# A change to a kernel

A Trainium2 kernel in raw Bass. Each change is traced through the code before it is run; then its result is given, and at the end why.

## The inputs

From the reference program:

~~~python
D_MODEL = 1024
BATCH = 1
SEQ = 256
DEPTH = 2
N_MIXERS = 3
D_PLE = 256
NORM_EPS = 1e-6
Q_BLOCK = 128
NEG_INF = -1e30
MLA_HEADS = 16
MLA_Q_RANK = 384
MLA_KV_RANK = 256
MLA_NOPE = 64
MLA_ROPE = 32
MLA_V = 64
ROPE_THETA = 10000.0
DIL_PATTERNS = ((128, 1), (512, 4), (2048, 16))
DIL_GROUPS = len(DIL_PATTERNS)
DIL_HEADS = 16
DIL_HEAD_DIM = 64
REL_BUCKETS = 32
REL_MAX_DIST = 2048
FOX_HEADS = 16
FOX_HEAD_DIM = 64
D_FF = -(-8 * D_MODEL // (3 * 256)) * 256
HEAD_DIM = 64
N_MIX_HEADS = D_MODEL // HEAD_DIM
CONV_WIDTH = D_MODEL // 4
CONV_GROUPS = CONV_WIDTH // HEAD_DIM
RET_HEADS = (N_MIX_HEADS - CONV_GROUPS) // 2
MOBA_HEADS = N_MIX_HEADS - CONV_GROUPS - RET_HEADS
RET_WIDTH = RET_HEADS * HEAD_DIM
MOBA_WIDTH = MOBA_HEADS * HEAD_DIM
IN_COLS = 4 * RET_WIDTH + 3 * MOBA_WIDTH + 3 * CONV_WIDTH
CONV_K = 3
RET_CHUNK = 128
MOBA_BLOCK = 256
MOBA_TOPK = 3
MOBA_Q_CHUNK = 16
REL_MAX_DIST_2 = 128
ROPE_BASE = 10000.0
DN_ALPHA = (2.0 * DEPTH) ** 0.25
def setup_inputs(seed=0):
    out = dict(first_inputs(seed))
    for name, value in second_inputs(seed + 1).items():
        if name != "x":
            out[name + "_2"] = value
    return out
def setup_inputs(seed=0):
    import zlib
    import numpy as np
    out = dict(_drawn_inputs(seed))
    spreads = {}
    factors = {'rel_bias_2': 4.709}
    for name, (base, spread) in spreads.items():
        noise = np.random.default_rng([zlib.crc32(name.encode()), seed]).standard_normal(out[name].shape)
        drawn = base * np.exp(spread * noise) if base else spread * noise
        out[name] = jnp.asarray(drawn.astype(out[name].dtype))
    for name, factor in factors.items():
        out[name] = (out[name] * factor).astype(out[name].dtype)
    return out
~~~

## The kernel

This version passes the check below. Parts that the changes do not touch are left out, as marked.

~~~python
from contextlib import ExitStack, contextmanager
import math
import numpy as np
import concourse.bass as bass
from concourse import mybir
F32 = mybir.dt.float32
F32R = mybir.dt.float32r
I32 = mybir.dt.int32
BF16 = mybir.dt.bfloat16
ALU = mybir.AluOpType
ACT = mybir.ActivationFunctionType
AX = mybir.AxisListType
P = 128
SEQ = 256
TB = SEQ // P
D = 1024
KT = D // P
D_FF = 2816
FT = D_FF // P
BANK = 512
W = 2048
SLOTS = 3
MLA_Q, MLA_KV, NOPE, ROPE, MLA_V = 384, 256, 64, 32, 64
# ... lines 24 to 26 left out
MLA_STEPS = 16 // MLA_GROUP
DIL = ((128, 1), (512, 4), (2048, 16))
NG = len(DIL)
PAIRS = 8
HD = 64
RH = 6
# ... lines 33 to 41 left out
PROJ_N, FFN_OUT_N = KT // 2, FT // 2
# ... lines 43 to 60 left out
C_DIL = C_TAIL0 + TAIL1
# ... lines 62 to 64 left out
FIRST = (C_TAIL0, C_TAIL1, C_L2 + len(MIX2_WIDTHS), C_L3 + len(MIX2_WIDTHS))
C_WO = FIRST
C_IN = tuple(c + PROJ_N for c in FIRST)
C_OUT = tuple(c + FT for c in C_IN)
C_GATE = tuple(c + FFN_OUT_N for c in C_OUT[:2])
C_PROJ = tuple(c + PROJ_N for c in C_GATE)
C_MIX = (C_MLA_A, C_DIL, C_L2, C_L3)
TURN_TILES = (8, 5, 8, 8, 8, 8, 8, 8, 3, 8, 8, 3, 8)
# ... lines 73 to 89 stand in the diff
    return {"wo": lambda: C_WO[l] + PROJ_N, "out": lambda: C_OUT[l] + FFN_OUT_N, "proj": lambda: C_PROJ[l] + 1}[name]() - 1
def rows_of(t):
    return TB * (t - T_FFN0)
def build(nc, x, pT, positions, inv_freq, gain_fm, shift_fm, gain_rows, onehot, rel_table, rel_table_2, causal, decay,
# ... lines 94 to 98 left out
    with ctx:
        def sb(name, shape, dt=F32, at=ctx):
            return at.enter_context(nc.sbuf_tensor(name, shape, dt))
# ... lines 102 to 107 left out
        t1 = sb("t1", [P, TB, D])
        xt_hi = sb("xt_hi", [P, KT, SEQ], F32R)
        xt_lo = sb("xt_lo", [P, KT, SEQ], F32R)
        ot_hi = sb("ot_hi", [P, KT, SEQ], F32R)
        ot_lo = sb("ot_lo", [P, KT, SEQ], F32R)
# ... lines 113 to 115 left out
        ident = sb("ident", [P, P])
        mask = sb("mask", [P, CAUSAL_W])
        gains = sb("gains", [P, len(GAINED + SHIFTED), KT])
# ... lines 119 to 132 left out
        rstd = sb("rstd", [P, 2 * RH])
# ... lines 134 to 141 left out
        with ExitStack() as part:
            ht_hi = sb("ht_hi", [P, FT, SEQ], F32R, part)
            ht_lo = sb("ht_lo", [P, FT, SEQ], F32R, part)
            rb_ffn = sb("rb_ffn", [P, SEQ], F32, part)
# ... lines 146 to 162 left out
        with ExitStack() as part:
# ... lines 164 to 168 left out
            rb_dil = sb("rb_dil", [P, SEQ], F32, part)
# ... lines 170 to 181 left out
        psum = ctx.enter_context(nc.psum_tensor("psum", [P, 8, BANK], F32))
# ... lines 183 to 188 left out
        staging = (gate, conv)
        unused = [s[:, :, :].rearrange("p a t -> p (a t)").bitcast(BF16)[:, 0:D] for s in staging]
        def table_of(tab, turns, t, kt):
            return tab[:, turns.index(t), kt:kt + 1]
# ... lines 193 to 195 left out
        chunk_used = sem("chunk_used")
# ... lines 197 to 211 left out
        rows_ready = sem("rows_ready")
# ... lines 213 to 217 left out
        turned = sem("turned")
        turned_hi = sem("turned_hi")
        xt_ready = sem("xt_ready")
# ... lines 221 to 245 left out
        ot_ready = sem("ot_ready")
# ... lines 247 to 256 left out
        d_ready = sem("d_ready")
# ... lines 258 to 283 left out
        def _(sp):
            def load_x(tb):
                sp.dma_start(h[:, tb, :], x[tb * P:(tb + 1) * P, :]).then_inc(x_in[tb], 16)
            def stream(name, at, u, i, per, first):
# ... lines 288 to 292 left out
                src = weights[name][first, :, off:off + width]
# ... lines 294 to 330 left out
        def _(pool):
# ... lines 332 to 349 left out
            for slot in range(2):
                pool.wait_ge(g_in[slot], 16 * 6)
            nc.gpsimd.tensor_tensor(t1[:, 0, :], t1[:, 0, :], gbuf[:, 0, :], ALU.mult).then_inc(pool_step, 1)
            pool.wait_ge(pool_step, 1)
            nc.gpsimd.tensor_tensor(h[:, 0, :], t1[:, 0, :], gbuf[:, 1, :], ALU.add).then_inc(out0_ready, 1)
        @block.tensor
        def _(pe):
            def mm(dst, lhsT, rhs, start, stop):
                return nc.tensor.matmul(dst, lhsT, rhs, start=start, stop=stop)
            def split_x(dst, x_hi, x_lo, hi, lo, start, stop):
                mm(dst, x_hi, hi, start, False)
                mm(dst, x_hi, lo, False, False)
                return mm(dst, x_lo, hi, False, stop)
            def split_w(dst, hi, lo, x_hi, x_lo, start, stop):
                mm(dst, hi, x_hi, start, False)
                mm(dst, hi, x_lo, False, False)
                return mm(dst, lo, x_hi, False, stop)
            def chunk(c, cols, more=0):
                pe.wait_ge(lo_split, c + 1 + more)
                s = c % SLOTS
# ... lines 370 to 395 stand in the diff
            def wide_chunk(c, m, n, lhs, at, y=False, down=False):
                hi, lo = chunk(c + m, D)
                for tb in range(TB):
                    ins = wide_block(tb, m, hi, lo, n, lhs, at, down)
                    if y and m == n - 1 and tb == 0:
                        ins.then_inc(y0_ready, 1)
                ins.then_inc(chunk_used, 1)
            def wide_block(tb, m, hi, lo, n, lhs, at, down):
                tok = slice(tb * P, (tb + 1) * P)
                dst = [psum[:, at[tb] + nb, :] for nb in range(2)]
                col = [slice(nb * BANK, (nb + 1) * BANK) for nb in range(2)]
                for j in range(2):
                    start, stop = m + j == 0, m == n - 1 and j == 1
                    kt = 2 * (n - 1 - m if down else m) + j
                    a_hi, a_lo = lhs[0][:, kt, tok], lhs[1][:, kt, tok]
                    for nb in range(2):
                        mm(dst[nb], a_hi, hi[:, j, col[nb]], start, False)
                    for nb in range(2):
                        mm(dst[nb], a_hi, lo[:, j, col[nb]], False, False)
# ... lines 415 to 457 stand in the diff
                        pair(SLOTS + u, i)
                for u in range(full * SLOTS, FT):
                    pair(u, 0)
                for m in range(FFN_OUT_N - 2):
                    pe.wait_ge(hidden_ready, l * FT + 2 * m + 2)
# ... lines 463 to 477 stand in the diff
                wide_chunk(C_PROJ[l], 0, 1, (p_hi[:, l], p_lo[:, l]), (4, 6), True)
                pe.wait_ge(sig_ready, TB * (l + 1))
            pe.wait_ge(ident_in, 16)
            turn(T_MLA, h, lambda tb: pe.wait_ge(x_in[tb], 16))
# ... lines 482 to 484 left out
            rows_product(2, MLA_A - BANK, range(KT), xt,
                         [psum[:, 1, 0:MLA_A - BANK], psum[:, 3, 0:MLA_A - BANK]], True, True)
            turn(T_MLA_C, a_rows, lambda tb: pe.wait_ge(a_copied, TB))
            gq, gk = MLA_GROUP * MLA_HD, MLA_GROUP * NOPE
            def mla_gemm(at, more=0, t=None):
# ... lines 490 to 496 stand in the diff
            def mla_turn(step):
                pe.wait_ge(roped, step + 1)
                pe.wait_ge(heads_copied, step + 1)
                for n, qk in enumerate((q_rows, k_rows)):
                    for hh in range(MLA_GROUP):
                        for tb in range(TB):
                            bank, off = 3 + 2 * n + hh // 2, (hh % 2) * SEQ + tb * P
# ... lines 504 to 542 left out
            with pe.Fori(0, MLA_STEPS - 2) as i:
# ... lines 544 to 547 left out
                mla_sum(i + 1, lambda: pe.wait_ge(ot_ready, i + 1))
            last = MLA_STEPS - 1
            mla_scores(last)
            for m in range(2):
# ... lines 552 to 571 stand in the diff
                kts = (range(0, 3), range(3, 6), range(6, 8))[n]
                rows_product(C_DIL + 6 * pair0 + 3 + n, 3 * P, kts, xt, [psum[:, 3, 0:3 * P], psum[:, 4, 0:3 * P]],
                             n == 0, n == 2, 6 * more)
            def d_scores(pair, par, hh):
                if hh == 0:
                    pe.wait_ge(dqk_copied, NG * (pair + 1))
                else:
                    pe.wait_ge(d_pt, 2 * pair + 1)
                rows = slice(64 * hh, 64 * hh + 64)
                for g in range(NG):
                    q, k = dqk[rows, par, g, 0, :], dqk[rows, par, g, 1, :]
                    mm(psum[:, 5, g * P:(g + 1) * P], q[:, 0:P], k[:, 0:P], True, True)
                    ins = mm(flat[:, 6 * BANK + g * SEQ:6 * BANK + (g + 1) * SEQ], q[:, P:SEQ], k[:, :], True, True)
                ins.then_inc(d_scored, 1)
# ... lines 586 to 591 left out
            def d_values_sum(pair, par, first=False):
                pe.wait_ge(d_pt, 2 * pair + 2)
                pe.wait_ge(d_copied, pair + 1)
                if not first:
                    pe.wait_ge(d_ready, pair)
# ... lines 597 to 607 left out
            def d_step(i0, par, more, first=False):
# ... lines 609 to 613 left out
                d_scores(pair, par, 1)
                d_tiles(2, i0 + 1, more)
                d_turn(pair, 1)
                d_values(0, i0 + 1, more)
# ... lines 618 to 627 stand in the diff
            with pe.Fori(0, PAIRS // 2 - 1) as i:
                for u in range(2):
                    d_step(1 + u, 1 - u, 2 * i)
            last = PAIRS - 1
            d_scores(last, 1, 0)
            pe.wait_ge(d_ready, 2)
# ... lines 634 to 662 stand in the diff
                for b, kts in enumerate((range(0, 3), range(3, 6), range(6, 8))):
                    rows_product(c + 9 + b, RW, kts, xt, [psum[:, 2, 0:RW], psum[:, 3, 0:RW]], b == 0, b == 2)
# ... lines 665 to 714 left out
                turn(t, t1, block_ready(t))
                pe.wait_ge(cv_copied, 3 * n + 3)
                pe.wait_ge(cv_ready, n + 1)
                wo(l, 0)
# ... lines 719 to 726 stand in the diff
                s = c % SLOTS
                act.wait_ge(landed[s], 16 * (c // SLOTS + 1) + 16 * turns)
                if c >= SLOTS:
                    act.wait_ge(chunk_used, c - SLOTS + 1 + more)
                width = HI_WIDTHS[c]
                nc.scalar.activation(w_hi[:, s, 0:width], raw[:, s, 0:width], ACT.Copy).then_inc(hi_split, 1)
# ... lines 733 to 758 stand in the diff
                for tb in range(TB):
                    if tb == 0:
                        act.wait_ge(y0_ready, YS.index(y) + 1)
                    else:
                        if between is not None:
                            between()
# ... lines 765 to 775 stand in the diff
                func = ACT.Silu if l < 2 else ACT.Gelu
                def tile(u, i):
                    ahead(C_IN[l] + u, SLOTS * i, i)
                    act.wait_ge(conv_ready, l * FT + u + 1 + SLOTS * i)
                    nc.scalar.activation(gate[:, u % SLOTS, :], conv[:, u % SLOTS, :], func).then_inc(gate_ready, 1)
                full = FT // SLOTS
                with act.Fori(0, full) as i:
                    for u in range(SLOTS):
                        tile(u, i)
                for u in range(full * SLOTS, FT):
                    tile(u, 0)
                if l >= 2:
                    load_norm(2 * (l - 2) + 1)
                for m in range(FFN_OUT_N - 1):
                    ahead(C_OUT[l] + m)
                last = lambda: ahead(C_OUT[l] + FFN_OUT_N - 1)
                if l < 2:
                    squares_y(("out", l), last)
                else:
                    last()
            def load_norm(count):
                act.wait_ge(h_rows, count)
                for slot in range(2):
                    load_gain(4 + 2 * count + slot, slot)
            def ple(l, t):
                turn_hi(t, xt_hi)
                for m in range(PROJ_N):
                    ahead(C_GATE[l] + m)
                act.wait_ge(chunk_used, C_PROJ[l])
                for tb in range(TB):
                    nc.scalar.activation(t1[:, tb, :], flat[:, 2 * tb * BANK:(2 * tb + 2) * BANK],
                                         ACT.Sigmoid).then_inc(sig_ready, 1)
                ahead(C_PROJ[l])
# ... lines 809 to 878 left out
            def mla_out(step):
                act.wait_ge(o_summed, step + 1)
                nc.scalar.activation(ot_hi[:, bass.ds(2 * step, 2), :].rearrange("p j t -> p (j t)"), psum[:, 7, :],
                                     ACT.Copy).then_inc(o_hi, 1)
# ... lines 883 to 906 left out
            last = MLA_STEPS - 1
            ahead(C_WO[0])
            mla_exp(last)
            ahead(C_WO[0] + 1)
# ... lines 911 to 921 stand in the diff
            ple(0, T_PLE0)
            load_gain(3, 1)
            turn_hi_rms(T_DIL)
            def load_dbias(pair, slot):
                of_head = bias_tiles[0:NG * 16, :, :].rearrange("(g r) q k -> r q g k", g=NG)
                for hh in range(2):
                    src = of_head[pair * 2 + hh]
                    act.dma_start(dbias[:, slot, hh, 0:3 * P].rearrange("p (g k) -> p g k", g=NG),
                                  src[:, :, P:]).then_inc(dbias_in[slot], 16)
                    act.dma_start(dbias[:, slot, hh, 3 * P:].rearrange("p (g k) -> p g k", g=NG),
                                  src).then_inc(dbias_in[slot], 16)
            def d_chunk(u, pair0, more, turns):
                ahead(C_DIL + 6 * pair0 + u, 6 * more, turns)
            def d_copy(par, pair0, more):
                act.wait_ge(chunk_used, C_DIL + 6 * pair0 + 6 + 6 * more)
# ... lines 937 to 945 left out
            def d_pcopy(pair, hh):
                act.wait_ge(d_turned, 2 * pair + hh + 1)
                nc.scalar.activation(probT1[:, hh].rearrange("p j q -> p (j q)"),
                                     flat[:, 5 * BANK:5 * BANK + 9 * P], ACT.Copy).then_inc(d_pt, 1)
            def d_out(pair):
                act.wait_ge(d_summed, pair + 1)
                nc.scalar.activation(ot_hi[:, bass.ds(pair, 1), :].rearrange("p j t -> p (j t)"), psum[:, 2, 0:SEQ],
                                     ACT.Copy).then_inc(d_hi, 1)
# ... lines 954 to 978 left out
            last = PAIRS - 1
            d_exp(last, 0)
            ahead(C_WO[1])
# ... lines 982 to 992 stand in the diff
            ple(1, T_PLE1)
            load_gain(5, 1)
            for l in (2, 3):
                n = l - 2
                c = C_MIX[l]
                act.wait_ge(rows_ready, rows_of((T_MIX2, T_MIX3)[n]) + TB)
                m_src = bias_tiles[NG * 16:, :, :].rearrange("h q k -> q h k")
                act.dma_start(mbias[:, :, near], m_src[:, :, P:2 * P]).then_inc(mbias_in, 16)
                act.dma_start(mbias[:, :, far], m_src).then_inc(mbias_in, 16)
                act.dma_start(dec[:, :, :], decay).then_inc(dec_in, 16)
                turn_hi((T_MIX2, T_MIX3)[n], xt_hi)
                for b in range(3):
                    ahead(c + 2 * b)
                    ahead(c + 2 * b + 1)
                    act.wait_ge(chunk_used, c + 2 * b + 2)
                    src = psum[:, 2 * (b % 2):2 * (b % 2) + 2, :]
# ... lines 1009 to 1014 left out
                for b in range(3):
                    ahead(c + 6 + b)
                    act.wait_ge(chunk_used, c + 7 + b)
# ... lines 1018 to 1021 left out
                act.wait_ge(chunk_used, c + 12)
                nc.scalar.activation(mvr[:, :, :, :].rearrange("p b h d -> p b (h d)"), psum[:, 2:4, 0:RW],
                                     ACT.Copy).then_inc(mv_copied, 1)
                act.wait_ge(ret_turned, n + 1)
                nc.scalar.activation(rqk[:, :, :].rearrange("p f t -> p (f t)"), flat[:, 0:RH * SEQ],
                                     ACT.Copy).then_inc(rqk_ready, 1)
# ... lines 1028 to 1056 left out
        def _(dve):
            v = nc.vector
            steps = [0, None, 0]
            def step(ins):
                steps[0] += 1
                ins.then_inc(dve_step, 1)
                dve.wait_ge(dve_step, steps[0] if steps[1] is None else steps[0] + steps[1] * steps[2])
            @contextmanager
            def loop(n, per):
                begin = steps[0]
# ... lines 1067 to 1101 left out
            squares = [0]
            def sums_ready():
                squares[0] += 1
                dve.wait_ge(squared, squares[0])
            def rms_r():
# ... lines 1107 to 1144 stand in the diff
                        v.tensor_tensor(conv[:, u % SLOTS, :], bank[:, 0:SEQ], rb_ffn[:, :], ALU.mult).then_inc(conv_ready, 1)
                    else:
                        cw = [fconv[:, l - 2, j, k:k + 1] if i is None else fconv[:, l - 2, bass.ds(j, 1), k:k + 1].rearrange("p a k -> p (a k)")
# ... lines 1148 to 1154 left out
                    hi = ht_hi[:, j, :] if i is None else ht_hi[:, bass.ds(j, 1), :].rearrange("p a t -> p (a t)")
                    lo = ht_lo[:, j, :] if i is None else ht_lo[:, bass.ds(j, 1), :].rearrange("p a t -> p (a t)")
# ... lines 1157 to 1163 left out
                    v.tensor_tensor(lo, hid, hi.bitcast(F32), ALU.subtract).then_inc(hidden_ready, 1)
                full = FT // SLOTS
                with loop(full, SLOTS * (3 if l < 2 else 4)) as i:
                    for u in range(SLOTS):
# ... lines 1168 to 1175 stand in the diff
                        dve.wait_ge(y0_ready, YS.index(("proj", l)) + 1)
                    else:
# ... lines 1178 to 1184 stand in the diff
                    else:
                        dve.wait_ge(chunk_used, y_chunk(*y) + 1)
                    step(v.scalar_tensor_tensor(t1[:, tb, :], h[:, tb, :], ALPHA, y_rows(y, tb), ALU.mult, ALU.add))
# ... lines 1188 to 1193 stand in the diff
                    if last and tb == 0:
                        ins.then_inc(h_rows, 1)
                    elif last:
                        step(ins)
# ... lines 1198 to 1203 stand in the diff
            def norm_loaded(load):
                for slot in range(2):
                    dve.wait_ge(g_in[slot], 16 * load)
            def norm_after_turn(count):
# ... lines 1208 to 1211 left out
                dve.wait_ge(h_rows, count)
# ... lines 1213 to 1249 left out
            half = ROPE // 2
# ... lines 1251 to 1281 left out
            def mla_out(at):
                dve.wait_ge(o_hi, at + 1)
                v.tensor_tensor(ot_lo[:, bass.ds(2 * at, 2), :].rearrange("p j t -> p (j t)"), psum[:, 7, :],
                                ot_hi[:, bass.ds(2 * at, 2), :].rearrange("p j t -> p (j t)").bitcast(F32),
                                ALU.subtract).then_inc(ot_ready, 1)
# ... lines 1287 to 1295 left out
            mla_step(0)
            with loop(MLA_STEPS - 2, 5) as i:
# ... lines 1298 to 1313 stand in the diff
                                rb_dil[:, :].unsqueeze(1).to_broadcast([P, 2, SEQ]), ALU.mult).then_inc(dqk_copied, 1)
            def d_step(pair, par, loads, ahead=True):
# ... lines 1316 to 1334 left out
                v.tensor_tensor(ot_lo[:, sl, :].rearrange("p j t -> p (j t)"), psum[:, 2, 0:SEQ],
                                ot_hi[:, sl, :].rearrange("p j t -> p (j t)").bitcast(F32), ALU.subtract).then_inc(d_ready, 1)
            for u in range(NG):
                d_qk(u, 0, 0)
            d_step(0, 0, 1)
            with loop(PAIRS // 2 - 1, 2 * 2 * 4) as i:
# ... lines 1341 to 1358 stand in the diff
                    qk = ret[:, :, part * RW:(part + 1) * RW].rearrange("p b (h d) -> p b h d", d=HD)
                    shape = [P, TB, RH, HD // 2]
# ... lines 1361 to 1414 left out
                for tb in range(TB):
                    v.tensor_tensor(rows[:, tb], rows[:, tb], ret[:, tb, 3 * RW:], ALU.mult).then_inc(rows_ready, 1)
                dve.wait_ge(cv_copied, 3 * n + 3)
                step(v.tensor_tensor(acc, acc, cv[:, 2], ALU.mult))
                step(v.tensor_copy(ot_hi[:, 6:8, :], acc))
                v.tensor_tensor(ot_lo[:, 6:8, :], acc, ot_hi[:, 6:8, :].bitcast(F32), ALU.subtract).then_inc(cv_ready, 1)
                dve.wait_ge(m_hi, n + 1)
# ... lines 1422 to 1436 stand in the diff
    if (c - C_MLA) % 3 < 2:
        HI_WIDTHS[c] = W
# ... lines 1439 to 1477 left out
def pad(chunk, width=W):
# ... lines 1479 to 1481 left out
def wide(w):
    return [tile(w, range(k, k + 2), slice(0, D)) for k in range(0, w.shape[0] // P, 2)]
def paired(w, n, left, right, step=P):
# ... lines 1485 to 1507 left out
        at = lambda g, kind: (3 * g + kind) * D + i * P
# ... lines 1509 to 1556 left out
~~~

## The check

Each version is built for the chip and then run in the instruction-level simulator with its race detector on. The run must end, and the outputs must be finite and agree with the reference within bounds. A version can fail by a data race, a semaphore race, a deadlock, NaN or inf, wrong values, a read of memory that it has not written, or a refusal by the build. The simulator fills memory that was never written with NaN and refuses most reads of bytes that still belong to an earlier tile.

## Change 1, to the kernel above

~~~diff
--- before.py
+++ after.py
@@ -73,17 +73,24 @@
 (T_MLA, T_MLA_C, T_FFN0, T_PLE0, T_DIL, T_FFN1, T_PLE1,
  T_MIX2, T_RET2, T_FFN2, T_MIX3, T_RET3, T_FFN3) = range(len(TURN_TILES))
 T_FFN = (T_FFN0, T_FFN1, T_FFN2, T_FFN3)
-TURN_BANKS = tuple((n + 1) // 2 for n in TURN_TILES)
+TURN_HALVES = tuple((n + 3) // 4 for n in TURN_TILES)
+TURN_BANKS = tuple(TB * n for n in TURN_HALVES)
 BANKS_BEFORE = tuple(sum(TURN_BANKS[:t]) for t in range(len(TURN_TILES)))
-TURN_AT = {T_MLA_C: (0, 1, 2), T_FFN0: (7, 0, 1, 2), T_DIL: (0, 1, 2, 3), T_FFN1: (5, 6, 7, 2), T_MIX2: (0, 1, 2, 3),
+TURN_AT = {T_MLA_C: (0, 1, 2, 3), T_PLE0: (2, 3, 4, 5), T_FFN0: (7, 0, 1, 2), T_DIL: (0, 1, 2, 3), T_FFN1: (5, 6, 7, 2), T_MIX2: (0, 1, 2, 3),
            T_RET2: (6, 7), T_RET3: (6, 7)}
-Y_AT = {("wo", 0): (3, 5), ("wo", 1): (0, 3)}
+Y_AT = {("wo", 0): (3, 5), ("wo", 1): (0, 3), ("out", 0): (0, 6)}
+FFN_AT = (3, 5, 4, 4)
+R_AT = {T_FFN0: 7, T_DIL: 7, T_FFN1: 0}
 BIAS_AT = (0, 1, 2, 7)
 GAINED = (T_MLA, T_MLA_C, T_FFN0, T_DIL, T_FFN1)
 SHIFTED = (T_FFN2, T_MIX3, T_FFN3)
 YS = (("wo", 0), ("out", 0), ("proj", 0), ("wo", 1), ("out", 1), ("proj", 1), ("wo", 2), ("out", 2), ("wo", 3), ("out", 3))
 def turn_at(t):
     return TURN_AT.get(t, (4, 5, 6, 7))
+def turn_parts(t, tb):
+    for k in range(TURN_HALVES[t]):
+        b = tb * TURN_HALVES[t] + k
+        yield b, turn_at(t)[b], range(4 * k, min(4 * k + 4, TURN_TILES[t]))
 def y_at(name, l):
     return Y_AT.get((name, l), (0, 2))
 def y_chunk(name, l):
@@ -370,26 +377,42 @@
                 n = W // cols
                 return (w_hi[:, s, 0:n * cols].rearrange("p (k n) -> p k n", n=cols),
                         w_lo[:, s, 0:n * cols].rearrange("p (k n) -> p k n", n=cols))
-            def arrive(t, kt):
-                if t is not None and kt % 2 == 0:
-                    pe.wait_ge(xt_ready, BANKS_BEFORE[t] + kt // 2 + 1)
+            def arrive(t, tb, kt):
+                if t is not None and kt % 4 == 0:
+                    pe.wait_ge(xt_ready, BANKS_BEFORE[t] + tb * TURN_HALVES[t] + kt // 4 + 1)
             def rows_product(c, cols, kts, lhs, banks, first, last, more=0, t=None):
                 hi, lo = chunk(c, cols, more)
                 for tb in range(TB):
                     tok = slice(tb * P, (tb + 1) * P)
                     for j, kt in enumerate(kts):
-                        if tb == 0:
-                            arrive(t, kt)
+                        arrive(t, tb, kt)
                         ins = split_x(banks[tb], lhs[0][:, kt, tok], lhs[1][:, kt, tok], hi[:, j, :], lo[:, j, :],
                                       first and j == 0, last and j == len(kts) - 1)
                 ins.then_inc(chunk_used, 1)
-            def tiles_product(c, bank, more=0, t=None):
+            def tiles_block(bank, hi, lo, tb, t=None):
+                tok = slice(tb * P, (tb + 1) * P)
+                for half in range(2):
+                    f = slice(half * P, (half + 1) * P)
+                    for kt in range(KT):
+                        if half == 0:
+                            arrive(t, tb, kt)
+                        ins = split_w(psum[:, bank, half * SEQ + tb * P:half * SEQ + (tb + 1) * P], hi[:, kt, f], lo[:, kt, f],
+                                      xt_hi[:, kt, tok], xt_lo[:, kt, tok], kt == 0, kt == KT - 1)
+                return ins
+            def begin(t, src, ready, c, cols, part):
+                turn_block(t, src, ready, 0)
+                first = chunk(c, cols)
+                part(0, *first, 0)
+                turn_block(t, src, ready, 1)
+                second = chunk(c + 1, cols)
+                part(1, *second, 0)
+                part(0, *first, 1).then_inc(chunk_used, 1)
+                part(1, *second, 1).then_inc(chunk_used, 1)
+            def tiles_product(c, bank, more=0):
                 hi, lo = chunk(c, 2 * P, more)
                 for half in range(2):
                     f = slice(half * P, (half + 1) * P)
                     for kt in range(KT):
-                        if half == 0:
-                            arrive(t, kt)
                         ins = split_w(psum[:, bank, half * SEQ:(half + 1) * SEQ], hi[:, kt, f], lo[:, kt, f],
                                       xt_hi[:, kt, :], xt_lo[:, kt, :], kt == 0, kt == KT - 1)
                 ins.then_inc(chunk_used, 1)
@@ -415,43 +438,45 @@
                     for nb in range(2):
                         ins = mm(dst[nb], a_lo, hi[:, j, col[nb]], False, stop)
                 return ins
-            def wide_end(c, n, lhs, at, down=False):
+            def wide_end(c, n, lhs, at, down=False, ready=lambda k: None):
                 parts = []
                 for m in (n - 2, n - 1):
                     hi, lo = chunk(c + m, D)
+                    ready(m - (n - 2))
                     parts.append((m, hi, lo))
                     ins = wide_block(0, m, hi, lo, n, lhs, at, down)
                 ins.then_inc(y0_ready, 1)
                 for m, hi, lo in parts:
                     wide_block(1, m, hi, lo, n, lhs, at, down).then_inc(chunk_used, 1)
+            def turn_block(t, src, ready, tb):
+                ready(tb)
+                for b, bank, kts in turn_parts(t, tb):
+                    for n, kt in enumerate(kts):
+                        ins = nc.tensor.transpose(psum[:, bank, n * P:(n + 1) * P], src[:, tb, kt * P:(kt + 1) * P], ident[:, :])
+                    ins.then_inc(turned, 1)
             def turn(t, src, ready):
                 for tb in range(TB):
-                    ready(tb)
-                    for kt in range(TURN_TILES[t]):
-                        at = (kt % 2) * SEQ + tb * P
-                        ins = nc.tensor.transpose(psum[:, turn_at(t)[kt // 2], at:at + P],
-                                                  src[:, tb, kt * P:(kt + 1) * P], ident[:, :])
-                        if tb == TB - 1 and (kt % 2 == 1 or kt == TURN_TILES[t] - 1):
-                            ins.then_inc(turned, 1)
+                    turn_block(t, src, ready, tb)
             def block_ready(t):
                 return lambda tb: pe.wait_ge(rows_ready, rows_of(t) + tb + 1)
-            def turn_r(count):
+            def turn_r(count, t):
                 pe.wait_ge(r_ready, count)
                 for tb in range(TB):
-                    ins = mm(psum[:, 7, tb * P:(tb + 1) * P], rstd[:, tb:tb + 1].to_broadcast([P, P]), ident[:, :], True, True)
+                    ins = mm(psum[:, R_AT[t], tb * P:(tb + 1) * P], rstd[:, tb:tb + 1].to_broadcast([P, P]), ident[:, :], True, True)
                 ins.then_inc(r_turned, 1)
             xt = (xt_hi, xt_lo)
             def ffn(l):
-                def pair(u, i, t=None):
+                def pair(u, i):
                     j = u
                     if u >= SLOTS:
                         pe.wait_ge(hidden_ready, l * FT + j - SLOTS + 1 + SLOTS * i)
-                    tiles_product(C_IN[l] + u, 4 + u % SLOTS, SLOTS * i, t)
-                pair(0, 0, T_FFN[l])
+                    tiles_product(C_IN[l] + u, FFN_AT[l] + u % SLOTS, SLOTS * i)
+                t = T_FFN[l]
+                begin(t, t1 if l >= 2 else h, block_ready(t), C_IN[l], 2 * P,
+                      lambda k, hi, lo, tb: tiles_block(FFN_AT[l] + k, hi, lo, tb, t if k == 0 else None))
                 if l < 2:
-                    turn_r((2, 4)[l])
-                for u in range(1, SLOTS):
-                    pair(u, 0)
+                    turn_r((2, 4)[l], t)
+                pair(2, 0)
                 full = FT // SLOTS
                 with pe.Fori(0, full - 1) as i:
                     for u in range(SLOTS):
@@ -463,15 +488,17 @@
                     wide_chunk(C_OUT[l], m, FFN_OUT_N, (ht_hi, ht_lo), y_at("out", l))
                 pe.wait_ge(hidden_ready, l * FT + FT)
                 wide_end(C_OUT[l], FFN_OUT_N, (ht_hi, ht_lo), y_at("out", l))
+            def wo_end(l, ready):
+                wide_end(C_WO[l], PROJ_N, (ot_hi, ot_lo), y_at("wo", l), l >= 2, ready)
             def wo(l, m):
                 wide_chunk(C_WO[l], m, PROJ_N, (ot_hi, ot_lo), y_at("wo", l), True, l >= 2)
-            def tail(l):
-                turn(T_FFN[l], t1 if l >= 2 else h, block_ready(T_FFN[l]))
-                ffn(l)
             def ple(l, t):
-                turn(t, h, block_ready(t))
-                for m in range(PROJ_N):
-                    arrive(t, 2 * m)
+                def gate_part(m, hi, lo, tb):
+                    arrive(t, tb, 0)
+                    return wide_block(tb, m, hi, lo, PROJ_N, xt, (0, 2), False)
+                begin(t, h, block_ready(t), C_GATE[l], D, gate_part)
+                for m in range(2, PROJ_N):
+                    arrive(t, 1, 4)
                     wide_chunk(C_GATE[l], m, PROJ_N, xt, (0, 2))
                 if l == 0:
                     pe.wait_ge(p_ready, 1)
@@ -490,7 +517,7 @@
                 c = C_MLA + 3 * at
                 rows_product(c, gq, range(3), xt, [psum[:, 3, 0:gq], psum[:, 4, 0:gq]], True, True, more, t)
                 if t is not None:
-                    arrive(t, 4)
+                    arrive(t, 1, 4)
                 kv = (xt_hi[:, 3:5, :], xt_lo[:, 3:5, :])
                 rows_product(c + 1, gk, range(2), kv, [psum[:, 5, 0:gk], psum[:, 5, gk:2 * gk]], True, True, more)
                 rows_product(c + 2, gk, range(2), kv, [psum[:, 6, 0:gk], psum[:, 6, gk:2 * gk]], True, True, more)
@@ -552,20 +579,16 @@
                 pe.wait_ge(ot_ready, m + 1)
                 wo(0, m)
             mla_probs(last)
-            pe.wait_ge(ot_ready, last)
-            wo(0, 2)
             mla_sum(last, lambda: None)
-            pe.wait_ge(ot_ready, last + 1)
-            wo(0, 3)
-            tail(0)
+            wo_end(0, lambda k: pe.wait_ge(ot_ready, last + k))
+            ffn(0)
             ple(0, T_PLE0)
-            turn(T_DIL, h, block_ready(T_DIL))
-            def d_tiles(u, pair0, more, first=False, t=None):
+            def d_tiles(u, pair0, more, first=False):
                 if u == 2:
                     pe.wait_ge(dqk_copied, NG * (pair0 + more) + 1)
                 elif not first:
                     pe.wait_ge(dqk_copied, NG * (pair0 + more))
-                tiles_product(C_DIL + 6 * pair0 + u, u % 2, 6 * more, t)
+                tiles_product(C_DIL + 6 * pair0 + u, u % 2, 6 * more)
             def d_values(n, pair0, more, first=False):
                 if n == 0 and not first:
                     pe.wait_ge(d_copied, pair0 + more)
@@ -618,10 +641,10 @@
                 d_values_sum(pair, par, first)
                 d_values(1, i0 + 1, more)
                 d_values(2, i0 + 1, more)
-            d_tiles(0, 0, 0, True, T_DIL)
-            turn_r(3)
-            for u in range(1, NG):
-                d_tiles(u, 0, 0, True)
+            begin(T_DIL, h, block_ready(T_DIL), C_DIL, 2 * P,
+                  lambda k, hi, lo, tb: tiles_block(k, hi, lo, tb, T_DIL if k == 0 else None))
+            turn_r(3, T_DIL)
+            d_tiles(2, 0, 0, True)
             for n in range(3):
                 d_values(n, 0, 0, True)
             d_step(0, 0, 0, True)
@@ -634,29 +657,33 @@
             pe.wait_ge(d_copied, PAIRS)
             wo(1, 0)
             d_turn(last, 0)
+            d_scores(last, 1, 1)
             pe.wait_ge(d_ready, 4)
             wo(1, 1)
-            d_scores(last, 1, 1)
-            pe.wait_ge(d_ready, 6)
-            wo(1, 2)
             d_turn(last, 1)
             d_values_sum(last, 1)
-            pe.wait_ge(d_ready, 8)
-            wo(1, 3)
-            tail(1)
+            wo_end(1, lambda k: pe.wait_ge(d_ready, 6 + 2 * k))
+            ffn(1)
             ple(1, T_PLE1)
             for l in (2, 3):
                 n = l - 2
                 c = C_MIX[l]
                 t = (T_MIX2, T_MIX3)[n]
-                turn(t, (h, t1)[n], block_ready(t))
-                for b in range(3):
+                def mix_part(half, hi, lo, tb):
+                    arrive(t, tb, 4 * half)
+                    tok = slice(tb * P, (tb + 1) * P)
+                    for j in range(4):
+                        kt = 4 * half + j
+                        ins = split_x(psum[:, tb, :], xt_hi[:, kt, tok], xt_lo[:, kt, tok], hi[:, j, :], lo[:, j, :],
+                                      kt == 0, kt == KT - 1)
+                    return ins
+                begin(t, (h, t1)[n], block_ready(t), c, BANK, mix_part)
+                for b in range(1, 3):
                     if b == 2:
                         pe.wait_ge(ret_copied, 3 * n + 1)
                     for half in range(2):
                         rows_product(c + 2 * b + half, BANK, range(4 * half, 4 * half + 4), xt,
-                                     [psum[:, 2 * (b % 2) + tb, :] for tb in range(TB)], half == 0, half == 1, 0,
-                                     t if b == 0 else None)
+                                     [psum[:, 2 * (b % 2) + tb, :] for tb in range(TB)], half == 0, half == 1)
                 for b in range(3):
                     tiles_product(c + 6 + b, 4 + b)
                 pe.wait_ge(ret_copied, 3 * n + 2)
@@ -719,8 +746,8 @@
                 pe.wait_ge(m_ready, n + 1)
                 wo(l, 1)
                 pe.wait_ge(xt_ready, BANKS_BEFORE[t] + TURN_BANKS[t])
-                wide_end(C_WO[l], PROJ_N, (ot_hi, ot_lo), y_at("wo", l), True)
-                tail(l)
+                wo_end(l, lambda k: None)
+                ffn(l)
         @block.scalar
         def _(act):
             def hi_part(c, more=0, turns=0):
@@ -733,26 +760,29 @@
             def ahead(c, more=0, turns=0):
                 if c + 2 < CHUNKS:
                     hi_part(c + 2, more, turns)
-            def turn_hi(t, dst):
-                for b in range(TURN_BANKS[t]):
+            def turn_hi_block(t, dst, tb):
+                tok = slice(tb * P, (tb + 1) * P)
+                for b, at, kts in turn_parts(t, tb):
                     act.wait_ge(turned, BANKS_BEFORE[t] + b + 1)
-                    kts = range(2 * b, min(2 * b + 2, TURN_TILES[t]))
-                    bank = psum[:, turn_at(t)[b], :]
-                    if t in SHIFTED:
-                        if b >= 2:
-                            act.wait_ge(xt_ready, BANKS_BEFORE[t] + b - 1)
-                        for j, kt in enumerate(kts):
-                            ins = nc.scalar.activation(staging[b % 2][:, j, :], bank[:, j * SEQ:(j + 1) * SEQ], ACT.Identity,
+                    if t in SHIFTED and b >= 2:
+                        act.wait_ge(xt_ready, BANKS_BEFORE[t] + b - 1)
+                    staged = staging[b % 2][:, :, :].rearrange("p a t -> p (a t)")
+                    for n, kt in enumerate(kts):
+                        src = psum[:, at, n * P:(n + 1) * P]
+                        if t in SHIFTED:
+                            ins = nc.scalar.activation(staged[:, n * P:(n + 1) * P], src, ACT.Identity,
                                                        scale=table_of(gains, GAINED + SHIFTED, t, kt),
                                                        bias=table_of(shifts, SHIFTED, t, kt))
-                    elif t in GAINED:
-                        for j, kt in enumerate(kts):
-                            ins = nc.scalar.activation(dst[:, kt, :], bank[:, j * SEQ:(j + 1) * SEQ], ACT.Copy,
+                        elif t in GAINED:
+                            ins = nc.scalar.activation(dst[:, kt, tok], src, ACT.Copy,
                                                        scale=table_of(gains, GAINED + SHIFTED, t, kt))
-                    else:
-                        ins = nc.scalar.activation(dst[:, kts.start:kts.stop, :].rearrange("p k t -> p (k t)"),
-                                                   bank[:, 0:len(kts) * SEQ], ACT.Copy)
+                    if t not in SHIFTED + GAINED:
+                        ins = nc.scalar.activation(dst[:, kts.start:kts.stop, tok],
+                                                   psum[:, at, 0:len(kts) * P].rearrange("p (k t) -> p k t", t=P), ACT.Copy)
                     ins.then_inc(turned_hi, 1)
+            def turn_hi(t, dst):
+                for tb in range(TB):
+                    turn_hi_block(t, dst, tb)
             def squares(tb, src, col):
                 nc.scalar.activation(unused[tb], src, ACT.Square, accum_out=stat[:, col:col + 1]).then_inc(squared, 1)
             def squares_y(y, between=None):
@@ -765,11 +795,10 @@
                         act.wait_ge(chunk_used, y_chunk(*y) + 1)
                     squares(tb, y_rows(y, tb), tb)
             def turn_hi_rms(t):
-                act.wait_ge(rows_ready, rows_of(t) + 1)
-                squares(0, h[:, 0, :], TB)
-                turn_hi(t, xt_hi)
-                act.wait_ge(rows_ready, rows_of(t) + 2)
-                squares(1, h[:, 1, :], TB + 1)
+                for tb in range(TB):
+                    turn_hi_block(t, xt_hi, tb)
+                    act.wait_ge(rows_ready, rows_of(t) + tb + 1)
+                    squares(tb, h[:, tb, :], TB + tb)
             def load_gain(row, slot):
                 act.dma_start(gbuf[:, slot, :], gain_rows[row:row + 1, :].to_broadcast([P, D])).then_inc(g_in[slot], 16)
             def ffn(l):
@@ -911,11 +940,10 @@
             mla_pT(last)
             ahead(C_WO[0] + 2)
             mla_out(last)
-            ahead(C_WO[0] + 3)
             act.wait_ge(rows_stored, 16 * (NG + 1))
             toeplitz = bass.AP(tensor=bias_rows.tensor, offset=P - 1, ap=[[SPAN, heads_all], [-1, P], [1, 2 * P]])
             act.dma_start(bias_tiles, toeplitz).then_inc(tiles_stored, 16)
-            squares_y(("wo", 0))
+            squares_y(("wo", 0), lambda: ahead(C_WO[0] + 3))
             turn_hi_rms(T_FFN0)
             load_gain(2, 0)
             ffn(0)
@@ -982,11 +1010,10 @@
             d_pcopy(last, 0)
             ahead(C_WO[1] + 1)
             d_exp(last, 1)
+            d_pcopy(last, 1)
             ahead(C_WO[1] + 2)
-            d_pcopy(last, 1)
             d_out(last)
-            ahead(C_WO[1] + 3)
-            squares_y(("wo", 1))
+            squares_y(("wo", 1), lambda: ahead(C_WO[1] + 3))
             turn_hi_rms(T_FFN1)
             load_gain(4, 0)
             ffn(1)
@@ -1107,38 +1134,44 @@
                 sums_ready()
                 sums_ready()
                 rsqrt_of({k: (stat[:, TB + k:TB + k + 1], 1.0 / D) for k in range(TB)}, RMS_EPS).then_inc(r_ready, 1)
-            def r_rows(rb, count):
+            def r_rows(rb, count, t):
                 dve.wait_ge(r_turned, count)
-                step(v.tensor_copy(rb[:, :], psum[:, 7, 0:SEQ]))
-            def add_rms_y(y, slot, load):
+                step(v.tensor_copy(rb[:, :], psum[:, R_AT[t], 0:SEQ]))
+            def add_rms_y(y, slot, load, t):
                 dve.wait_ge(g_in[slot], 16 * load)
                 for tb in range(TB):
                     sums_ready()
                     v.tensor_tensor(t1[:, tb, :], y_rows(y, tb), gbuf[:, slot, :], ALU.mult)
+                    if tb == 1:
+                        turn_lo_block(t, xt_hi, xt_lo, 0)
                     step(rsqrt_of({2 + tb: (stat[:, tb:tb + 1], 1.0 / D)}, RMS_EPS))
                     v.scalar_tensor_tensor(h[:, tb, :], t1[:, tb, :], rstd[:, 2 + tb:3 + tb], h[:, tb, :],
                                            ALU.mult, ALU.add).then_inc(rows_ready, 1)
+                turn_lo_block(t, xt_hi, xt_lo, 1)
+            def turn_lo_block(t, hi, lo, tb):
+                tok = slice(tb * P, (tb + 1) * P)
+                for b, at, kts in turn_parts(t, tb):
+                    dve.wait_ge(turned_hi, BANKS_BEFORE[t] + b + 1)
+                    tiles = lambda a: a[:, kts.start:kts.stop, tok]
+                    wide = lambda a: a[:, 0:len(kts) * P].rearrange("p (k t) -> p k t", t=P)
+                    if t in SHIFTED:
+                        staged = wide(staging[b % 2][:, :, :].rearrange("p a t -> p (a t)"))
+                        step(v.tensor_copy(tiles(hi), staged))
+                        ins = v.tensor_tensor(tiles(lo), staged, tiles(hi).bitcast(F32), ALU.subtract)
+                    elif t in GAINED:
+                        for n, kt in enumerate(kts):
+                            ins = v.scalar_tensor_tensor(lo[:, kt, tok], psum[:, at, n * P:(n + 1) * P],
+                                                         table_of(gains, GAINED + SHIFTED, t, kt),
+                                                         hi[:, kt, tok].bitcast(F32), ALU.mult, ALU.subtract)
+                    else:
+                        ins = v.tensor_tensor(tiles(lo), wide(psum[:, at, :]), tiles(hi).bitcast(F32), ALU.subtract)
+                    ins.then_inc(xt_ready, 1)
             def turn_lo(t, hi, lo):
-                for b in range(TURN_BANKS[t]):
-                    dve.wait_ge(turned_hi, BANKS_BEFORE[t] + b + 1)
-                    kts = range(2 * b, min(2 * b + 2, TURN_TILES[t]))
-                    bank = psum[:, turn_at(t)[b], :]
-                    if t in SHIFTED:
-                        step(v.tensor_copy(hi[:, kts.start:kts.stop, :], staging[b % 2][:, 0:2, :]))
-                        ins = v.tensor_tensor(lo[:, kts.start:kts.stop, :], staging[b % 2][:, 0:2, :],
-                                              hi[:, kts.start:kts.stop, :].bitcast(F32), ALU.subtract)
-                    elif t in GAINED:
-                        for j, kt in enumerate(kts):
-                            ins = v.scalar_tensor_tensor(lo[:, kt, :], bank[:, j * SEQ:(j + 1) * SEQ],
-                                                         table_of(gains, GAINED + SHIFTED, t, kt),
-                                                         hi[:, kt, :].bitcast(F32), ALU.mult, ALU.subtract)
-                    else:
-                        tiles = lambda a: a[:, kts.start:kts.stop, :].rearrange("p k t -> p (k t)")
-                        ins = v.tensor_tensor(tiles(lo), bank[:, 0:len(kts) * SEQ], tiles(hi).bitcast(F32), ALU.subtract)
-                    ins.then_inc(xt_ready, 1)
+                for tb in range(TB):
+                    turn_lo_block(t, hi, lo, tb)
             def ffn(l):
                 def tile(u, i):
-                    bank = psum[:, 4 + u % SLOTS, :]
+                    bank = psum[:, FFN_AT[l] + u % SLOTS, :]
                     j = u if i is None else u + SLOTS * i
                     dve.wait_ge(chunk_used, C_IN[l] + j + 1)
                     if l < 2:
@@ -1168,8 +1201,7 @@
                         tile(u, i)
                 for u in range(full * SLOTS, FT):
                     tile(u, None)
-            def ple(l, t):
-                turn_lo(t, xt_hi, xt_lo)
+            def ple(l):
                 for tb in range(TB):
                     dve.wait_ge(sig_ready, TB * l + tb + 1)
                     if tb == 0:
@@ -1178,7 +1210,8 @@
                         dve.wait_ge(chunk_used, C_PROJ[l] + 1)
                     step(v.tensor_tensor(t1[:, tb, :], t1[:, tb, :], flat[:, (4 + 2 * tb) * BANK:(6 + 2 * tb) * BANK], ALU.mult))
                     v.tensor_tensor(h[:, tb, :], h[:, tb, :], t1[:, tb, :], ALU.add).then_inc(rows_ready, 1)
-            def layer_norm(y, last=False):
+            def layer_norm(y, t=None):
+                last = t is None
                 for tb in range(TB):
                     if tb == 0:
                         dve.wait_ge(y0_ready, YS.index(y) + 1)
@@ -1188,6 +1221,8 @@
                     v.bn_stats(bn6[:, tb, 0, :], t1[:, tb, 0:BANK])
                     step(v.bn_stats(bn6[:, tb, 1, :], t1[:, tb, BANK:]))
                     step(v.bn_aggr(mv[:, tb, :], bn6[:, tb, :, :]))
+                    if tb == 1 and not last:
+                        turn_lo_block(t, xt_hi, xt_lo, 0)
                     step(rsqrt_of({tb: (mv[:, tb, 1:2], 1.0)}, LN_EPS))
                     ins = v.tensor_scalar(t1[:, tb, :], t1[:, tb, :], mv[:, tb, 0:1], rstd[:, tb:tb + 1],
                                           ALU.subtract, ALU.mult)
@@ -1198,6 +1233,8 @@
                         norm_rows(tb).then_inc(rows_ready, 1)
                     else:
                         ins.then_inc(rows_ready, 1)
+                if not last:
+                    turn_lo_block(t, xt_hi, xt_lo, 1)
             def norm_rows(tb):
                 step(v.tensor_tensor(t1[:, tb, :], t1[:, tb, :], gbuf[:, 0, :], ALU.mult))
                 return v.tensor_tensor(h[:, tb, :], t1[:, tb, :], gbuf[:, 1, :], ALU.add)
@@ -1298,16 +1335,15 @@
                 mla_step(i + 1)
             mla_softmax(MLA_STEPS - 1)
             mla_out(MLA_STEPS - 1)
-            add_rms_y(("wo", 0), 0, 1)
-            turn_lo(T_FFN0, xt_hi, xt_lo)
+            add_rms_y(("wo", 0), 0, 1, T_FFN0)
             rms_r()
-            r_rows(rb_ffn, 1)
+            r_rows(rb_ffn, 1, T_FFN0)
             ffn(0)
-            add_rms_y(("out", 0), 1, 1)
-            ple(0, T_PLE0)
+            add_rms_y(("out", 0), 1, 1, T_PLE0)
+            ple(0)
             turn_lo(T_DIL, xt_hi, xt_lo)
             rms_r()
-            r_rows(rb_dil, 2)
+            r_rows(rb_dil, 2, T_DIL)
             def d_qk(u, par, pair):
                 dve.wait_ge(chunk_used, C_DIL + 6 * pair + u + 1)
                 v.tensor_tensor(dqk[:, par, u], psum[:, u % 2, :].rearrange("p (a t) -> p a t", a=2),
@@ -1341,18 +1377,18 @@
                 for u in range(2):
                     d_step(1 + u + 2 * i, 1 - u, 1 + u + i)
             d_step(PAIRS - 1, 1, PAIRS // 2, False)
-            add_rms_y(("wo", 1), 0, 2)
-            turn_lo(T_FFN1, xt_hi, xt_lo)
+            add_rms_y(("wo", 1), 0, 2, T_FFN1)
             rms_r()
-            r_rows(rb_ffn, 3)
+            r_rows(rb_ffn, 3, T_FFN1)
             ffn(1)
-            add_rms_y(("out", 1), 1, 2)
-            ple(1, T_PLE1)
+            add_rms_y(("out", 1), 1, 2, T_PLE1)
+            ple(1)
             for l in (2, 3):
                 n = l - 2
                 c = C_MIX[l]
-                turn_lo((T_MIX2, T_MIX3)[n], xt_hi, xt_lo)
-                if n == 1:
+                if n == 0:
+                    turn_lo(T_MIX2, xt_hi, xt_lo)
+                else:
                     norm_after_turn(2)
                 dve.wait_ge(ret_copied, 3 * n + 2)
                 for part in range(2):
@@ -1422,15 +1458,14 @@
                 v.tensor_tensor(ot_lo[:, 3:6, :].rearrange("p j t -> p (j t)"), flat[:, 4 * BANK:4 * BANK + 3 * SEQ],
                                 ot_hi[:, 3:6, :].rearrange("p j t -> p (j t)").bitcast(F32), ALU.subtract).then_inc(m_ready, 1)
                 turn_lo((T_RET2, T_RET3)[n], ot_hi, ot_lo)
-                layer_norm(("wo", l))
-                turn_lo(T_FFN[l], xt_hi, xt_lo)
+                layer_norm(("wo", l), T_FFN[l])
                 norm_after_turn(1 + 2 * n)
                 ffn(l)
                 if l == 2:
-                    layer_norm(("out", l))
+                    layer_norm(("out", l), T_MIX3)
                 else:
                     norm_loaded(6)
-                    layer_norm(("out", l), True)
+                    layer_norm(("out", l))
 STAGE_WIDTHS = {name: ws for name, _, ws in STAGES}
 HI_WIDTHS = [w for _, n, ws in STAGES for _ in range(n) for w in ws]
 for c in range(C_MLA, C_TAIL0):
~~~

### Trace

1. The diff, in order.
- Constants: transpose banks are now per (token block, group of four tiles). T_MLA_C goes from banks (0,1,2) to (0,1,2,3). T_PLE0, `("out", 0)`, `FFN_AT` and `R_AT` are set.
- PE: `arrive` takes `tb`. New `tiles_block`, `begin`, `turn_block`, `wo_end`. `wide_end` gains `ready`. ffn, ple, dilated and mix starts use `begin`. `mla_gemm` ends its wait with `arrive(t, 1, 4)`.
- ACT: `turn_hi_block`, reordered `turn_hi_rms`, the last wo `ahead` moved into `squares_y`.
- DVE: `turn_lo_block`, block 0 split inside `add_rms_y` and `layer_norm`, and bank reads through `FFN_AT` and `R_AT`.

2. Bank counts. `TURN_HALVES = (n + 3) // 4` gives 2 for 8 tiles, 2 for 5 and 1 for 3. `TURN_BANKS` is then 4, 4 and 2. Every `turn_at` tuple has that length: T_MLA_C has 4, T_RET2 and T_RET3 have `(6, 7)`. `turn_parts` increments once per part on `turned`, `turned_hi` and `xt_ready`, so the counts agree with `BANKS_BEFORE`.

3. T_MLA_C by hand. Tiles are 0..4. For tb 0: b=0 is bank 0 (kt 0..3), b=1 is bank 1 (kt 4). For tb 1: b=2 is bank 2 (kt 0..3), b=3 is bank 3 (kt 4, columns 0:128). `turn(T_MLA_C, a_rows, ...)` issues all four parts before the gemm. The earlier products in banks 0..3 are covered by `a_copied` reaching TB, so the transposes themselves land safely.

4. What writes bank 3 next? `mla_gemm` begins with `rows_product(c, gq, range(3), xt, [psum[:, 3, 0:gq], psum[:, 4, 0:gq]], ...)`. On tb 0, kt 0, `arrive(t, 0, 0)` waits for `xt_ready >= BANKS_BEFORE + 1`, meaning that only b=0 (bank 0) has been split. kt 1 and 2 wait for nothing. The matmul then writes bank 3 from column 0, with start set. The tile at b=3 is in those columns.

5. Who still has to read bank 3? T_MLA_C is in `GAINED`. In `turn_hi_block` ACT reads `psum[:, at, n * P:(n + 1) * P]` with at=3 after `turned` for b=3, and in `turn_lo_block` DVE reads the same bank again, after `turned_hi` for b=3, before `xt_ready` reaches BANKS_BEFORE + 4. DVE handles b in order, so at `xt_ready` = BANKS_BEFORE + 1 its read of b=3 still lies three parts ahead.

6. Does another wait close it? `chunk` waits for `lo_split`, which tells of weight splitting; the ACT half runs two chunks ahead through `hi_part(c + 2)` and does not name the bank. tb 1 of the product waits for b=2 through `arrive(t, 1, 0)`. `arrive(t, 1, 4)`, the only wait for b=3, stands after the whole q product. So PE has written bank 3 for tb 0 before that wait. In the old layout the five tiles took banks 0, 1 and 2, so bank 3 was free. The first call of `mla_gemm` is in left-out lines, but `t` exists for exactly this transpose and the printed body has no earlier wait.

7. Would queue order help? PE's order covers only its own transposes before the matmul, not the reads by ACT and DVE. The Trainium skill's PSUM page says that a TensorE write and a ScalarE or VectorE access on one bank and quadrant must be kept apart by semaphores, since the hardware does not arbitrate. Nothing here does that. The overwritten kt 4 tile would also spoil the kv half, but the unordered access comes first.

8. FFN0. wo is in 3,4 and 5,6; block 0 turns into 7,0 and block 1 into 1,2. `tiles_block` writes banks 3 and 4, whose y block 0 was read before `rows_ready` for block 0. `pair(2, 0)` writes bank 5 after block 1 arrived, hence after y block 1 was read. The r product in bank 7 follows b=0's split. No clash.

9. PLE0. Block 0 is in 2,3 and block 1 in 4,5. The gate's tb 0 writes 0,1; tb 1 writes 2,3 after `arrive(t, 1, 0)`, which implies b=0 and b=1 are finished. The projection in 4..7 follows `arrive(t, 1, 4)`. Ordered.

10. T_DIL, FFN1, FFN2, mixes. In T_DIL bank 0 is written after b=0, bank 1 after half 0's kt 4 wait for b=1. FFN1 uses 5 and 6 the same way, with r in bank 0 after y block 0 was read. FFN2 does so with 4 and 5. In `mix_part` bank 1 is written on tb 1, after b=2, so b=1 is done. T_MIX3 turns into 4..7, away from banks 0 and 1.

11. Could a hang precede it? For wo, `between` runs after `y0_ready`; its `hi_part(C_WO+5)` needs `chunk_used` C_WO+3, which PE gives at the first tb 1 block of `wide_end` without needing ACT. DVE then gets its second `squared`, and `turn_hi_block` for block 0 follows on ACT. No cycle appears, and all this runs later than the MLA step.

12. Weighing. The certain lack of order is in bank 3 at the first MLA gemm: PE overwrites it after b=0 alone while ACT and DVE still owe reads of b=3. It is met early, before any other changed region, and the race detector should report it ahead of any value check. The forecast is a data race in PSUM; the only reserve is the unprinted call site.

Verdict before the run: it fails with a data race (chance of passing: 6 in 100).

### Result

The version failed with a data race.

~~~text
PsumBankConflict: PSUM bank conflict (core 0): PE WRITE(psum) and the earlier Activation READ(psum) both use PSUM bank 3, partitions 0-31, and nothing orders them: the earlier instruction is Activation instruction #44 and engine PE is only synchronized with Activation instructions through #38.
Prior Instruction I-7384 : ACT Activation wait:S[turned]>=8 out=[dt.float32r@xt_hi_set+1152:[[2048, 128], [1, 128]]] in=[dt.float32@psum_set+1536:[[4096, 128], [1, 128]], 0, dt.float32@gains_set+12:[[64, 128], [1, 1]], 0] func=ActivationFunctionType.Copy  update:S[turned_hi]++1
Current Instruction I-717 :  PE Matmult wait:S[xt_ready]>=5 out=[dt.float32@psum_set+1536:[[4096, 128], [1, 384]]] in=[dt.float32r@w_hi_set:[[6144, 128], [1, 384]], dt.float32r@xt_hi_set:[[2048, 128], [1, 128]]] start_tensor_calc=True stop_tensor_calc=False tile_size=(128, 128) tile_position=(0, 0) 
~~~

## Trying a fix

Steps 4 to 6 found it: PE's I-717 waits only `xt_ready>=5`, while ACT's I-7384, waiting `turned>=8`, reads bank 3. Put b=0 there. Separately, for T_MIX3 ACT awaits both `rows_ready` blocks before `turn_hi`, while DVE awaits `turned_hi` before the second: reorder ACT.

~~~diff
--- before.py
+++ after.py
@@ -77,5 +77,5 @@
 TURN_BANKS = tuple(TB * n for n in TURN_HALVES)
 BANKS_BEFORE = tuple(sum(TURN_BANKS[:t]) for t in range(len(TURN_TILES)))
-TURN_AT = {T_MLA_C: (0, 1, 2, 3), T_PLE0: (2, 3, 4, 5), T_FFN0: (7, 0, 1, 2), T_DIL: (0, 1, 2, 3), T_FFN1: (5, 6, 7, 2), T_MIX2: (0, 1, 2, 3),
+TURN_AT = {T_MLA_C: (3, 0, 1, 2), T_PLE0: (2, 3, 4, 5), T_FFN0: (7, 0, 1, 2), T_DIL: (0, 1, 2, 3), T_FFN1: (5, 6, 7, 2), T_MIX2: (0, 1, 2, 3),
            T_RET2: (6, 7), T_RET3: (6, 7)}
 Y_AT = {("wo", 0): (3, 5), ("wo", 1): (0, 3), ("out", 0): (0, 6)}
@@ -1023,4 +1023,5 @@
                 n = l - 2
                 c = C_MIX[l]
+                turn_hi((T_MIX2, T_MIX3)[n], xt_hi)
                 act.wait_ge(rows_ready, rows_of((T_MIX2, T_MIX3)[n]) + TB)
                 m_src = bias_tiles[NG * 16:, :, :].rearrange("h q k -> q h k")
@@ -1028,5 +1029,4 @@
                 act.dma_start(mbias[:, :, far], m_src).then_inc(mbias_in, 16)
                 act.dma_start(dec[:, :, :], decay).then_inc(dec_in, 16)
-                turn_hi((T_MIX2, T_MIX3)[n], xt_hi)
                 for b in range(3):
                     ahead(c + 2 * b)
~~~

The existing `arrive(t, 0, 0)` now covers every ACT and DVE read of bank 3 before the first gemm writes it. The same four banks are used, so no count moves. The reordered ACT lines let block 0 of T_MIX3 be split before `rows_ready` for block 1, and the DMAs keep their wait. The left-out ACT lines before T_FFN2 and T_FFN3 may hold a similar wait, which is the main risk. Chance of passing: 76 in 100.

The patched version passed the check.

The run confirms that the patched version builds, ends, and has no race and right values in the simulator; it was not run on a chip. Moving b=0 to bank 3 cures the race with no wait added and keeps the split by token block. The ACT reorder gives up only the early issue of the `mbias` and `dec` DMAs, ahead of `turn_hi`. No run tested it alone, so the T_MIX3 hang is read from the code. The forecast's risk about left-out ACT lines was a guess and did not come true.

## Why change 1 failed

The deciding rule is in the message and on the Trainium skill's PSUM page: two engines on one bank and quadrant need a semaphore, and the hardware does not arbitrate. Before the change the q product wrote bank 3 too, but T_MLA_C used banks 0 to 2. A chip could raise `PSUM_COLLISION` or lose the tile.

The rule for T_MIX3: a wait for both token blocks must not stand before work that the second block's release itself awaits.

The trace in hindsight. Steps 3 to 6 decided it. Step 11 ran only wo by hand, and its "No cycle appears" does not hold for T_MIX3. There DVE's `layer_norm(("out", l), T_MIX3)` calls `turn_lo_block(t, xt_hi, xt_lo, 0)` at tb 1, before block 1's `rows_ready`, and ACT's wait for `rows_of(...) + TB` stood before `turn_hi`. The race stopped the failing run first, so the hang was never run; the patched version lacks the cycle. Step 6's reserve about the unprinted call site is settled by the message: nothing orders the two, and PE is only synchronized with Activation instructions through #38, while the read is #44. Step 12's "before any other changed region" is too wide: `turn(T_MLA, ...)` and its split are changed too, and they run earlier.

To carry over. When a PSUM staging layout takes an extra bank, check that the first product writing that bank waits for the part held there, not only for the part it reads. When a producer is made to turn block 0 before releasing block 1, check every consumer that still waits for both blocks before turning.
